# A change to a kernel

A Trainium2 kernel in Tile. Each change is traced through the code before it is run; then its result is given, and at the end why.

## The reference

~~~python
import numpy as np
def setup_inputs():
    batch, dim = 1024, 4096
    return {
        "x": np.random.randn(batch, dim).astype(np.float32),
        "y": np.random.randn(batch, dim).astype(np.float32),
    }
def reference(x: np.ndarray, y: np.ndarray) -> np.ndarray:
    z = x * y
    return (0.5 * z * (1 + np.tanh(np.sqrt(2 / np.pi) * (z + 0.044715 * z ** 3)))).astype(np.float32)
import numpy as _np_drawn
_drawn = setup_inputs
def setup_inputs():
    _np_drawn.random.seed(50398192)
    return _drawn()
~~~

## The kernel

This version passes the check below.

~~~python
from contextlib import ExitStack
import concourse.bass as bass
import concourse.tile as tile
from concourse import bass_utils, mybir
from concourse._compat import with_exitstack
F32 = mybir.dt.float32
GELU = mybir.ActivationFunctionType.Gelu_apprx_tanh
PIECES = [(0, 1280), (1280, 17664), (17664, 32768)]
Y_LOADS = [(1280, 17664, 4056), (17664, 32768, 0), (0, 1280, 15104)]
Y_FREE = [0, 3, 4]
STEPS = [[4096] * 4, [2048] * 7 + [768], [1280]]
STORES = [(1280, 17664), (17664, 32768), (0, 1280)]
Y_BUF = 20440
def _hoist(nc, issued):
    here = nc.cur_bb.bb.instructions
    first = nc.main_func.blocks[0].instructions
    for ins in issued:
        del here[next(k for k, i in enumerate(here) if i is ins or i.name == ins.name)]
    engine = issued[0].engine
    at = next(
        k
        for k, i in enumerate(first)
        if i.engine == engine and type(i).__name__ == "InstDrain"
    )
    first[at:at] = issued
@with_exitstack
def kernel_body(
    ctx: ExitStack,
    tc: tile.TileContext,
    x: bass.AP,
    y: bass.AP,
    out: bass.AP,
):
    nc = tc.nc
    P = nc.NUM_PARTITIONS
    def columns(t, a, b):
        flat = t.flatten_outer_dims().rearrange("r c -> (r c)")
        pa, pb = next(q for q in PIECES if q[0] <= a and b <= q[1])
        return flat[P * pa : P * pb].rearrange("(p c) -> p c", p=P)[:, a - pa : b - pa]
    tc.close()
    tc.compile()
    xs = nc.alloc_sbuf_tensor("xs", [P, PIECES[-1][1]], F32).ap()
    ys = nc.alloc_sbuf_tensor("ys", [P, Y_BUF], F32).ap()
    sem_x = [nc.alloc_semaphore(f"sem_x{i}") for i in range(len(PIECES))]
    sem_y = [nc.alloc_semaphore(f"sem_y{i}") for i in range(len(Y_LOADS))]
    sem_mul = nc.alloc_semaphore("sem_mul")
    sem_act = nc.alloc_semaphore("sem_act")
    sem_o = [nc.alloc_semaphore(f"sem_o{i}") for i in range(len(STORES))]
    def load_x(i, engine=nc.sync):
        a, b = PIECES[i]
        return engine.dma_start(out=xs[:, a:b], in_=columns(x, a, b)).then_inc(sem_x[i], 16)
    def load_y(i):
        a, b, r = Y_LOADS[i]
        return nc.sync.dma_start(
            out=ys[:, r : r + b - a], in_=columns(y, a, b)
        ).then_inc(sem_y[i], 16)
    _hoist(nc, [load_x(0).ins])
    _hoist(nc, [load_x(1, nc.scalar).ins])
    nc.sync.wait_ge(sem_x[0], 16)
    load_y(0)
    load_x(2)
    for i in range(1, len(Y_LOADS)):
        if Y_FREE[i]:
            nc.sync.wait_ge(sem_mul, Y_FREE[i])
        load_y(i)
    nc.scalar.wait_ge(sem_x[0], 16)
    n = 0
    done = {}
    for i, (a, b, r) in enumerate(Y_LOADS):
        for j, (xa, xb) in enumerate(PIECES):
            if xa <= a < xb:
                nc.vector.wait_ge(sem_x[j], 16)
        nc.vector.wait_ge(sem_y[i], 16)
        c = a
        for w in STEPS[i]:
            nc.vector.tensor_mul(
                out=xs[:, c : c + w],
                in0=xs[:, c : c + w],
                in1=ys[:, r + c - a : r + c - a + w],
            ).then_inc(sem_mul, 1)
            n += 1
            done[c + w] = n
            nc.scalar.wait_ge(sem_mul, n)
            nc.scalar.activation(
                out=xs[:, c : c + w], in_=xs[:, c : c + w], func=GELU
            ).then_inc(sem_act, 1)
            c += w
    for i, (a, b) in enumerate(STORES):
        if i == 0:
            nc.sync.wait_ge(sem_y[-2], 16)
        nc.sync.wait_ge(sem_act, done[b])
        nc.sync.dma_start(out=columns(out, a, b), in_=xs[:, a:b]).then_inc(sem_o[i], 16)
    for i in range(len(STORES) - 1):
        nc.sync.wait_ge(sem_o[i], 16)
    nums = sorted(s.num for s in [*sem_x, *sem_y, *sem_o[:-1], sem_mul, sem_act])
    assert nums == list(range(nums[0], nums[-1] + 1))
    nc.sync.sem_clear(range(nums[0], nums[-1] + 1))
    nc.sync.wait_ge(sem_o[-1], 16).then_inc(sem_o[-1], -16)
_INS = ['x', 'y']
_OUTS = [((1024, 4096), 'float32')]
def kernel(**inputs):
    import numpy as _np
    import concourse.bacc as _bacc
    import concourse.tile as _tile
    from concourse import mybir as _mybir
    from concourse.bass_utils import run_bass_kernel_spmd as _run
    nc = _bacc.Bacc("TRN2", target_bir_lowering=False, num_devices=1)
    arrays, args = {}, []
    for name in _INS:
        a = _np.ascontiguousarray(inputs[name])
        if a.dtype.kind in "iu":
            a = a.astype(_np.int64)
        arrays[f"in_{name}_dram"] = a
        args.append(nc.dram_tensor(f"in_{name}_dram", a.shape, _mybir.dt.from_np(a.dtype), kind="ExternalInput").ap())
    for i, (shape, dtype) in enumerate(_OUTS):
        dt = _mybir.dt.from_np(_np.dtype(dtype))
        args.append(nc.dram_tensor(f"out_{i}_dram", shape, dt, kind="ExternalOutput").ap())
    with _tile.TileContext(nc) as tc:
        kernel_body(tc, *args)
    r = _run(nc, [arrays], core_ids=[0])
    got = tuple(r.results[0][f"out_{i}_dram"] for i in range(len(_OUTS)))
    return got[0]
~~~

## The check

Each version is built for the chip and then run in the instruction-level simulator with its race detector on. The run must end, and the outputs must be finite and agree with the reference within bounds. A version can fail by a data race, a semaphore race, a deadlock, NaN or inf, wrong values, a read of memory that it has not written, or a refusal by the build. The simulator fills memory that was never written with NaN and refuses most reads of bytes that still belong to an earlier tile. Tile gives a tile its slot at its first write; tiles of one tag take their slots in the order in which the code first writes them, while other ready work may be reordered; a deadlock over slots is found when the kernel is built.

## Change 1, to the kernel above

~~~diff
--- before.py
+++ after.py
@@ -5,12 +5,13 @@
 from concourse._compat import with_exitstack
 F32 = mybir.dt.float32
 GELU = mybir.ActivationFunctionType.Gelu_apprx_tanh
-PIECES = [(0, 1280), (1280, 17664), (17664, 32768)]
-Y_LOADS = [(1280, 17664, 4056), (17664, 32768, 0), (0, 1280, 15104)]
+PIECES = [(0, 2560), (2560, 18944), (18944, 34048)]
+LANES = {0: 2, 2560: 1, 18944: 1}
+Y_LOADS = [(2560, 18944, 2776), (18944, 34048, 0), (0, 2560, 15104)]
 Y_FREE = [0, 3, 4]
-STEPS = [[4096] * 4, [2048] * 7 + [768], [1280]]
-STORES = [(1280, 17664), (17664, 32768), (0, 1280)]
-Y_BUF = 20440
+STEPS = [[4160, 4096, 4096, 4032], [2048] * 7 + [768], [2560]]
+STORES = [(2560, 18944), (18944, 34048), (0, 2560)]
+Y_BUF = 19160
 def _hoist(nc, issued):
     here = nc.cur_bb.bb.instructions
     first = nc.main_func.blocks[0].instructions
@@ -35,8 +36,12 @@
     P = nc.NUM_PARTITIONS
     def columns(t, a, b):
         flat = t.flatten_outer_dims().rearrange("r c -> (r c)")
-        pa, pb = next(q for q in PIECES if q[0] <= a and b <= q[1])
-        return flat[P * pa : P * pb].rearrange("(p c) -> p c", p=P)[:, a - pa : b - pa]
+        at = 0
+        for pa, pb in PIECES:
+            rows = P // LANES[pa]
+            if pa <= a and b <= pb:
+                return flat[at : at + rows * (pb - pa)].rearrange("(p c) -> p c", p=rows)
+            at += rows * (pb - pa)
     tc.close()
     tc.compile()
     xs = nc.alloc_sbuf_tensor("xs", [P, PIECES[-1][1]], F32).ap()
@@ -48,11 +53,11 @@
     sem_o = [nc.alloc_semaphore(f"sem_o{i}") for i in range(len(STORES))]
     def load_x(i, engine=nc.sync):
         a, b = PIECES[i]
-        return engine.dma_start(out=xs[:, a:b], in_=columns(x, a, b)).then_inc(sem_x[i], 16)
+        return engine.dma_start(out=xs[:: LANES[a], a:b], in_=columns(x, a, b)).then_inc(sem_x[i], 16)
     def load_y(i):
         a, b, r = Y_LOADS[i]
         return nc.sync.dma_start(
-            out=ys[:, r : r + b - a], in_=columns(y, a, b)
+            out=ys[:: LANES[a], r : r + b - a], in_=columns(y, a, b)
         ).then_inc(sem_y[i], 16)
     _hoist(nc, [load_x(0).ins])
     _hoist(nc, [load_x(1, nc.scalar).ins])
@@ -89,7 +94,7 @@
         if i == 0:
             nc.sync.wait_ge(sem_y[-2], 16)
         nc.sync.wait_ge(sem_act, done[b])
-        nc.sync.dma_start(out=columns(out, a, b), in_=xs[:, a:b]).then_inc(sem_o[i], 16)
+        nc.sync.dma_start(out=columns(out, a, b), in_=xs[:: LANES[a], a:b]).then_inc(sem_o[i], 16)
     for i in range(len(STORES) - 1):
         nc.sync.wait_ge(sem_o[i], 16)
     nums = sorted(s.num for s in [*sem_x, *sem_y, *sem_o[:-1], sem_mul, sem_act])
~~~

### Trace

1. The hunks, in order.
   - Constants: `PIECES` becomes (0,2560), (2560,18944), (18944,34048). `LANES` is new, 2 for the first piece and 1 for the others. `Y_LOADS` offsets, `STEPS`, `STORES` and `Y_BUF` (20440 to 19160) follow.
   - `columns`: a running offset `at` replaces `P * pa`, the row count is `P // LANES[pa]`, and the column slice is gone.
   - `load_x`, `load_y` and the store: the SBUF side takes a partition step, `xs[:: LANES[a], ...]` and `ys[:: LANES[a], ...]`.
   - Unchanged: semaphores, the waits, `tensor_mul` and `activation`, which still use `xs[:, ...]` and `ys[:, ...]`.

2. Space. `xs` takes 34048 * 4 = 136192 bytes per partition. `ys` takes 19160 * 4 = 76640. The sum is 212832 bytes. The old sum is 131072 + 81760 = 212832, the same number. The usable space is about 208 KiB, so next to nothing remains, but the old kernel, with the same sum, passes. The space fits.

3. Does `columns` cover DRAM exactly once?
   - Piece 0: rows = 64, 64 * 2560 = 163840 elements from 0.
   - Piece 1: rows = 128, 128 * 16384 = 2097152 elements from 163840.
   - Piece 2: 128 * 15104 = 1933312 elements from 2260992, ending at 4194304 = 1024 * 4096.
   
   The dropped slice `[:, a - pa : b - pa]` would matter for a partial piece, but every entry of `Y_LOADS` and `STORES` is a whole piece. x, y and out use the same mapping, so elements pair up correctly.

4. Is the stepped DMA operand legal, and does its shape match? `xs[::2, 0:2560]` names partitions 0, 2, ..., 126, which is 64 rows of 2560. The DRAM side is [64, 2560]. The step is in dim 0, which is where the Trainium skill's SBUF page says an access takes its partitions. That page's rule of exactly one row per step binds compute engines, and the compute operands here keep step 1. Each row is one contiguous run of 10240 bytes, so the descriptor count is small. For lanes 1, `xs[::1, ...]` is the full 128 rows. Nothing in these operands is refused by the printed rules.

5. Are the `ys` slots free when they are overwritten?
   - Load 0 fills 2776..19160. Its steps are 4160, 4096, 4096, 4032, sum 16384. After three products, columns up to 2776 + 12352 = 15128 are consumed.
   - Load 1 writes 0..15104 after `sem_mul` >= 3. Since 15104 <= 15128, the fourth product, which reads 15128..19160, is untouched.
   - Load 2 writes 15104..17664 on even partitions after `sem_mul` >= 4, when all of load 0 has been read. Load 1 ends at 15104, so the two do not overlap.
   
   The waits hold with the new numbers.

6. Step counts and `done`. Loop i=0 runs c from 2560 through 6720, 10816, 14912 to 18944, n = 4. Loop i=1 has seven steps of 2048 and one of 768: 18944 + 14336 + 768 = 34048, n = 12. Loop i=2 is one step, c = 0 to 2560, n = 13. `done[18944]` = 4, `done[34048]` = 12 and `done[2560]` = 13 all exist. Each store waits `sem_act` for that count. The vector engine waits `sem_x[1]`, `sem_x[2]`, `sem_x[0]` in that order, since a = 2560 lies only in piece 1, a = 18944 only in piece 2, and a = 0 only in piece 0.

7. Semaphores. Each DMA still adds 16 to its own semaphore, whichever engine count the 64-row shape uses. The sync queue waits for `sem_x[0]`, then issues the y loads in order, waiting for 3 and 4 products. Those products need `sem_x[1]` from the scalar queue and `sem_y[0]` from sync, both issued before those waits. No cycle appears. The final clear is over the same names, after the waits for the first two stores; the last store's wait follows it, on a semaphore outside the clear.

8. Who writes the bytes the last product reads? The line is `in0=xs[:, c : c + w]` with c = 0 and w = 2560, over all 128 partitions. The only earlier writer of `xs` columns 0..2560 is `load_x(0)`, whose destination is `xs[:: LANES[a], a:b]` with `LANES[0]` = 2, so partitions 0, 2, ..., 126. The other loads write columns 2560..18944 and 18944..34048. The products and activations before the thirteenth write only columns from 2560 upward. No memset appears in the kernel. So odd partitions 1, 3, ..., 127 of columns 0..2560 are never written before this read, 64 * 2560 elements.

9. Does the other operand have the same gap? `in1=ys[:, 15104:17664]`: the even rows come from load 2. The odd rows still hold piece 1's y data from load 0, which covered 2776..19160 on all rows, and `sem_y[0]` was awaited before the first product. That operand is stale but written on odd rows. The unwritten bytes are only in `xs`.

10. Can the unwritten lanes reach the output? The store of piece 0 is `in_=xs[:: LANES[a], a:b]`, even rows only, and the skill's VectorE page says each partition lane is an independent pipeline with no cross-lane path. The stored values on even rows are therefore right and finite. The bad data stays in odd lanes, with nothing exported. The fault therefore does not appear as wrong output values. It lies in the read itself, which happens on every schedule, since no instruction anywhere fills those rows.

11. Weighing. Addressing, space, slot reuse, counts and semaphores all close. One fault remains and it is certain: the thirteenth `tensor_mul` reads 64 odd partitions of `xs` that nothing has written. The check counts such a read as a failure, and it comes before the NaN product it would create. The neighbouring reading is that the simulator names it as NaN on the way; a smaller chance is that only the stored rows are judged and the version gets through. The forecast is a read of never-written memory at the multiply of piece 0.

Verdict before the run: it reads memory that it has not written, or goes out of bounds (chance of passing: 14 in 100).

### Result

The version read memory that it had not written, or went out of bounds.

~~~text
RuntimeError: Attempt to read data for sbuf tensor xs (id: 6) accessed memory that's partially uninitialized
~~~

## Trying a fix

Step 8 found it: the message's `xs` is partially uninitialized on the odd partitions of columns 0 to 2560. A stepped compute operand is barred, so `nc.vector.memset` fills those columns before `load_x(0)`, with `sem_fill` ordering the two writes; the stepped DMAs stay.

~~~diff
--- before.py
+++ after.py
@@ -49,4 +49,5 @@
     sem_x = [nc.alloc_semaphore(f"sem_x{i}") for i in range(len(PIECES))]
     sem_y = [nc.alloc_semaphore(f"sem_y{i}") for i in range(len(Y_LOADS))]
+    sem_fill = nc.alloc_semaphore("sem_fill")
     sem_mul = nc.alloc_semaphore("sem_mul")
     sem_act = nc.alloc_semaphore("sem_act")
@@ -60,5 +61,7 @@
             out=ys[:: LANES[a], r : r + b - a], in_=columns(y, a, b)
         ).then_inc(sem_y[i], 16)
-    _hoist(nc, [load_x(0).ins])
+    nc.vector.memset(xs[:, 0 : PIECES[0][1]], 0.0).then_inc(sem_fill, 1)
+    nc.sync.wait_ge(sem_fill, 1)
+    load_x(0)
     _hoist(nc, [load_x(1, nc.scalar).ins])
     nc.sync.wait_ge(sem_x[0], 16)
@@ -98,5 +101,5 @@
     for i in range(len(STORES) - 1):
         nc.sync.wait_ge(sem_o[i], 16)
-    nums = sorted(s.num for s in [*sem_x, *sem_y, *sem_o[:-1], sem_mul, sem_act])
+    nums = sorted(s.num for s in [*sem_x, *sem_y, *sem_o[:-1], sem_fill, sem_mul, sem_act])
     assert nums == list(range(nums[0], nums[-1] + 1))
     nc.sync.sem_clear(range(nums[0], nums[-1] + 1))
~~~

Every partition of columns 0 to 2560 is written before the thirteenth product, and the chain `sem_fill`, `load_x(0)`, `sem_x[0]` orders memset, load and product. Odd rows give 0 times old finite y. No space is added, and `sem_fill` joins the contiguous clear after sync has waited for it. The first load is no longer hoisted, which removes no dependency. The remaining risk is a second fault in the stepped DMAs, so passing is likely. Chance of passing: 86 in 100.

The patched version passed the check.

The run confirms that writing every row of the first piece before the thirteenth product removes the refused read, and that the stepped DMAs and `columns` give right values in the simulator; the patched version was not run on a chip. The patch cures the fault that the check names: the bytes are now really written, though no stored value depends on them. It gives up the hoist of `load_x(0)`, which now waits for the memset. A separate DMA into `xs[1::2, 0:2560]`, with a wait for it before the thirteenth product, could leave that load hoisted; this was not run.

## Why change 1 failed

The rule that a read of never-written memory fails, whether or not its result is stored, comes from the check. Before the change, `load_x(0)` wrote `xs[:, a:b]` at full height, the same partitions that the product reads, so no row lacked a writer.

On a chip (not run) this read should do no harm. The store takes even rows only, and the Trainium skill's VectorE page makes each partition lane independent, while ScalarE's function is applied per element. Garbage in odd lanes is never exported.

The trace in hindsight. Step 8 decided it: it looked for a writer on every partition that the product reads, not just on the columns. Steps 2, 3, 5 and 6 hold when recounted: the space total of 212832 bytes, the offsets 163840 and 2260992, the boundary 15128 against 15104, and the counts 4, 12 and 13.

The first result settles the doubt left in step 11, whether the version would get through on its correct stored rows: the checker refuses the read itself. The pass of the patched version bears out step 4, since the stepped DMA operands are kept there and both build and run in the simulator. It also bears out step 9: the stale odd rows of `ys` are still read and are not refused.

To carry over. When a change loads only some partitions of a buffer, check that every compute instruction on those columns reads no other partitions, or that something else wrote the others before the read; correct exported rows do not excuse the read.
